# A change to a kernel

A Trainium2 kernel in Tile. Each change is traced through the code before it is run; then its result is given, and at the end why.

## The inputs

From the reference program:

~~~python
D_MODEL = 1024
BATCH = 1
SEQ = 512
DEPTH = 1
D_MIX = D_MODEL
HEAD_DIM = 64
ATTN_WIDTH = D_MIX // 2
CONV_WIDTH = D_MIX - ATTN_WIDTH
N_HEADS = ATTN_WIDTH // HEAD_DIM
N_KV_HEADS = 2
GQA_GROUP = N_HEADS // N_KV_HEADS
KV_WIDTH = N_KV_HEADS * HEAD_DIM
N_CONV_GROUPS = CONV_WIDTH // HEAD_DIM
WINDOW = 128
CONV_K = 3
IN_WIDTH = ATTN_WIDTH + 2 * KV_WIDTH + 3 * CONV_WIDTH
N_KEYS = 128
N_EXPERTS = N_KEYS * N_KEYS
PEER_HEADS = 8
PEER_TOPK = 16
D_KEY = 256
D_HALF = D_KEY // 2
PEER_CHUNK = 128
EPS = 1e-6
NEG = -1e30
DEPTH_2 = 2
N_MIXERS = 2
MLA_HEADS = 8
MLA_Q_LORA = 256
MLA_KV_LORA = 256
MLA_NOPE = 128
MLA_ROPE = 64
MLA_V = 128
ROPE_THETA = 10000.0
Q_BLOCK = 128
HGRN_HEADS = 8
HGRN_DK = D_MODEL // HGRN_HEADS
HGRN_DV = D_MODEL // HGRN_HEADS
HGRN_CHUNK = 64
D_FF = ((8 * D_MODEL // 3 + 255) // 256) * 256
D_PLE = 256
LN_EPS = 1e-5
RMS_EPS = 1e-6
DEEPNORM_ALPHA = (2 * DEPTH_2) ** 0.25
DEEPNORM_BETA = (8 * DEPTH_2) ** -0.25
_drawn_inputs = setup_inputs
def setup_inputs(seed=0):
    out = dict(first_inputs(seed))
    for name, value in second_inputs(seed + 1).items():
        if name != "x":
            out[name + "_2"] = value
    return out
def setup_inputs(seed=0):
    import zlib
    import numpy as np
    out = dict(_drawn_inputs(seed))
    spreads = {}
    factors = {'norm1_g': 3.454,
     'b_in': 3.007,
     'attn_sinks': 8.0,
     'attn_out_g': 5.021,
     'conv_out_g': 5.349,
     'b_out': 4.044,
     'norm2_g': 4.016,
     'final_g': 3.237,
     'mla_q_norm_2': 8.0,
     'mla_kv_norm_2': 8.0,
     'hgrn_lb_logits_2': 8.0,
     'hgrn_out_norm_2': 5.839}
    for name, (base, spread) in spreads.items():
        noise = np.random.default_rng([zlib.crc32(name.encode()), seed]).standard_normal(out[name].shape)
        drawn = base * np.exp(spread * noise) if base else spread * noise
        out[name] = __import__('jax').numpy.asarray(drawn.astype(out[name].dtype))
    for name, factor in factors.items():
        out[name] = (out[name] * factor).astype(out[name].dtype)
    return out
~~~

## The kernel

This version passes the check below. Parts that the changes do not touch are left out, as marked.

~~~python
import itertools
import numpy as np
import concourse.bass as bass
import concourse.tile as tile
from concourse import mybir
from concourse.masks import make_identity
F32 = mybir.dt.float32
F16 = mybir.dt.float16
F32R = mybir.dt.float32r
I32 = mybir.dt.int32
U32 = mybir.dt.uint32
AF = mybir.ActivationFunctionType
ALU = mybir.AluOpType
AX = mybir.AxisListType
PSUM = bass.MemoryType.PSUM
DRAM = bass.MemoryType.DRAM
def _kn(w, ncol):
    K, N = w.shape
    return np.ascontiguousarray(
        w.reshape(K // 128, 128, N // ncol, ncol).transpose(2, 1, 0, 3)
    ).reshape(N // ncol, 128, K // 128 * ncol)
def _kh(w, kk):
    K, N = w.shape
    return np.ascontiguousarray(
        w.reshape(K // 128 // kk, kk, 128, N // 512, 512).transpose(3, 0, 2, 1, 4)
    ).reshape(N // 512, K // 128 // kk, 128, kk * 512)
_COLS = [
# ... lines 28 to 33 left out
_ROWS = ["gate1", "gate2", "b_out", "final_g", "ln_mix_g0", "ln_mix_b0", "ln_ffn_g0", "ln_ffn_b0",
         "ln_mix_g1", "ln_mix_b1", "ln_ffn_g1", "ln_ffn_b1"]
_LEVELS = (64, 32, 16, 8, 4, 2, 1)
_ALPHA = float(np.float32(4.0 ** 0.25))
_COLAT = {}
# ... lines 39 to 42 left out
_NCOLS = _n
_WIN_PERM = np.concatenate(
# ... lines 45 to 50 left out
def _layout(i):
    f = np.float32
    L = {}
    b_ada = i["b_ada"].reshape(6, 1024)
    vec = {
# ... lines 56 to 63 left out
        "inv_freq": np.tile((10000.0 ** (-np.arange(0, 64, 2) / 64.0)).astype(f), 4),
# ... lines 65 to 123 left out
    sq, tq = q, np.arange(128)[None, :]
# ... lines 125 to 130 left out
class _Kernel:
    def __init__(self, tc, a, dbg=None):
        self.tc, self.nc, self.a, self.dbg = tc, tc.nc, a, dbg or (lambda *x: None)
    def col(self, name, j=0, n=1):
        o = _COLAT[name][0] + j
        return self.cols[:, o:o + n]
    def bcast_row(self, pool, src, n, name, tag=None, bufs=1):
        t = pool.tile([128, n], F32, tag=tag or name, name=name, bufs=bufs)
        self.nc.sync.dma_start(t, bass.AP(tensor=src.tensor, offset=src.offset, ap=[[0, 128], [1, n]]))
        return t
    def brow(self, pool, name, bufs=5):
        return self.bcast_row(pool, self.a["rows"][_ROWS.index(name)], 1024, "brow", "b4", bufs)
    def split(self, full, h, l, eng="act"):
        nc = self.nc
        if eng == "act":
            nc.scalar.activation(h, full, AF.Copy)
        else:
            nc.vector.tensor_copy(h, full)
        nc.vector.tensor_tensor(l, full, h.bitcast(F32), ALU.subtract)
    def wload(self, src):
        n = src.shape[-1]
        raw = self.wpool.tile([128, n], F32, tag="raw", name="raw", bufs=4)
        self.nc.sync.dma_start(raw, src)
        wh = self.wpool.tile([128, n], F32R, tag="wh", name="wh", bufs=5)
        wl = self.wpool.tile([128, n], F32R, tag="wl", name="wl", bufs=5)
        self.split(raw, wh, wl)
        return wh, wl
    def mm3(self, out, A, B, first, last):
        nc = self.nc
        nc.tensor.matmul(out, A[0], B[0], start=first, stop=False)
        nc.tensor.matmul(out, A[0], B[1], start=False, stop=False)
        nc.tensor.matmul(out, A[1], B[0], start=False, stop=last)
    def gemm_fm(self, xs, chunks, consume):
        K = len(xs)
        for c, src in enumerate(chunks):
            wh, wl = self.wload(src)
            wh = wh.rearrange("p (k n) -> p k n", k=K)
            wl = wl.rearrange("p (k n) -> p k n", k=K)
            for m in range(wh.shape[2] // 128):
                ps = self.psa.tile([128, 512], F32, tag="a", name="psa")
                s = slice(m * 128, m * 128 + 128)
                for k in range(K):
                    self.mm3(ps, (wh[:, k, s], wl[:, k, s]), xs[k], k == 0, k == K - 1)
                consume(c * (wh.shape[2] // 128) + m, ps)
    def gemm_tm(self, xs, halves, consume):
        K = len(xs)
        for n, chunks in enumerate(halves):
            ws = []
            for src in chunks:
                wh, wl = self.wload(src)
                wh = wh.rearrange("p (k n) -> p k n", n=512)
                wl = wl.rearrange("p (k n) -> p k n", n=512)
                ws += [(wh[:, k, :], wl[:, k, :]) for k in range(wh.shape[1])]
            for t in range(4):
                ps = self.psv.tile([128, 512], F32, tag="v", name="psv")
                s = slice(t * 128, t * 128 + 128)
                for k in range(K):
                    self.mm3(ps, (xs[k][0][:, s], xs[k][1][:, s]), ws[k], k == 0, k == K - 1)
                consume(n, t, ps)
    def rstd(self, out, ss, scale, eps_tile):
        self.nc.scalar.activation(out, ss, AF.Sqrt, bias=eps_tile, scale=scale)
        self.nc.vector.reciprocal(out, out)
    def to_fm(self, xn, A, B, n=8):
        nc = self.nc
        xs = []
        for k in range(n):
            pt = self.pst.tile([128, 512], F32, tag="t", name="pt")
            for t in range(4):
                nc.tensor.transpose(pt[:, t * 128:(t + 1) * 128], xn[t][:, k * 128:(k + 1) * 128],
                                    self.ident)
            full = self.work.tile([128, 512], F32, tag="full", name="full", bufs=2)
            h = self.xpool.tile([128, 512], F32R, tag="xh", name="xh", bufs=8)
            l = self.xpool.tile([128, 512], F32R, tag="xl", name="xl", bufs=8)
            if A is None:
                nc.vector.tensor_copy(full, pt)
                nc.scalar.activation(h, pt, AF.Copy)
            elif B is None:
                nc.vector.tensor_scalar(full, pt, A[:, k:k + 1], None, ALU.mult)
                nc.scalar.activation(h, pt, AF.Copy, scale=A[:, k:k + 1])
            else:
                nc.vector.tensor_scalar(full, pt, A[:, k:k + 1], B[:, k:k + 1], ALU.mult, ALU.add)
                nc.scalar.activation(h, pt, AF.Identity, bias=B[:, k:k + 1], scale=A[:, k:k + 1])
            nc.vector.tensor_tensor(l, full, h.bitcast(F32), ALU.subtract)
            xs.append((h, l))
        return xs
    def rms_tokens(self, x, pool, d=1024, eps=None):
        nc = self.nc
        xn = []
        for t in range(4):
            j = self.work.tile([128, d], F32, tag="sq", name="sq", bufs=1)
            ss = self.small.tile([128, 1], F32, tag="ss", name="ss", bufs=4)
            nc.scalar.activation(j, x[t], AF.Square, accum_out=ss)
            r = self.small.tile([128, 1], F32, tag="r", name="r", bufs=4)
            self.rstd(r, ss, 1.0 / d, self.eps6)
            o = pool.tile([128, d], F32, tag="b4", name="xn", bufs=5)
            nc.vector.tensor_scalar(o, x[t], r, None, ALU.mult)
            xn.append(o)
        return xn
    def ada_acc(self, s, pool, bufs=5):
        nc = self.nc
        acc = pool.tile([128, 1024], F32, tag="b4", name="acc", bufs=bufs)
        for k in range(8):
            w = self.wpool.tile([128, 1024], F32, tag="raw", name="rawa", bufs=4)
            nc.sync.dma_start(w, self.a["w_ada"][s, k])
            if k == 0:
                nc.vector.tensor_scalar(acc, w, self.sc[:, 0:1], None, ALU.mult)
            else:
                nc.vector.scalar_tensor_tensor(acc, w, self.sc[:, k:k + 1], acc, ALU.mult, ALU.add)
            if k < 7:
                yield
        self.acc = acc
    def ada_col(self, s, bias, out, pool, plus=0.0, bufs=5):
        nc = self.nc
        yield from self.ada_acc(s, pool, bufs)
        pt = self.pst.tile([128, 512], F32, tag="t", name="ptc")
        for j in range(8):
            nc.tensor.matmul(pt[:, j:j + 1], self.acc[:, j * 128:(j + 1) * 128], self.ones[:, 0:1])
        nc.vector.scalar_tensor_tensor(out, pt[:, 0:8], plus, self.col(bias, 0, 8), ALU.add, ALU.add)
        yield
    def ada_row(self, s, brow, out, pool, bufs=5):
        nc = self.nc
        yield from self.ada_acc(s, pool, bufs)
        nc.sync.dma_start(out, bass.AP(tensor=self.a["rows"].tensor,
                                       offset=self.a["rows"][_ROWS.index(brow)].offset,
                                       ap=[[0, 128], [1, 1024]]))
        for h in range(2):
            pt = self.pst.tile([128, 512], F32, tag="t", name="ptr")
            nc.tensor.matmul(pt, self.ones, self.acc[:, h * 512:(h + 1) * 512])
            c = slice(h * 512, h * 512 + 512)
            nc.vector.tensor_tensor(out[:, c], pt, out[:, c], ALU.add)
        yield
    def mixer0(self):
        tc, nc, a = self.tc, self.nc, self.a
        with tc.tile_pool(name="m0", bufs=1) as p:
            xt = []
            for t in range(4):
                x = self.res.tile([128, 1024], F32, tag="res", name="x", bufs=4)
                nc.sync.dma_start(x, a["x"][t * 128:(t + 1) * 128, :])
                xt.append(x)
            self.sc = self.const.tile([128, 8], F32, name="sc")
            nc.scalar.activation(self.sc, self.col("c", 0, 8), AF.Silu)
            swmask = p.tile([128, 256], F32, name="swmask")
            nc.sync.dma_start(swmask, a["k_swmask"])
            blk = p.tile([128, 128], F32, name="blk")
            nc.sync.dma_start(blk, a["k_blk64"])
            sinks = self.bcast_row(p, a["sinks"], 8, "sinks")
            ada = {n: p.tile([128, 8], F32, name=n) for n in ("s1p", "B1", "s2p", "B2")}
            ada["gate1"] = p.tile([128, 1024], F32, name="gate1")
            for _ in self.ada_col(1, "b_scale1", ada["s1p"], p, plus=1.0):
                pass
            A1 = self.const.tile([128, 8], F32, name="A1")
# ... lines 282 to 292 left out
            for j in range(4):
                mixh.append(p.tile([128, 512], F32R, name=f"mixh{j}"))
                mixl.append(p.tile([128, 512], F32R, name=f"mixl{j}"))
            vt = p.tile([128, 4, 128], F32, name="vt")
            def consume(n, ps):
                b = self.col("b_in", n)
                next(later, None)
                next(later, None)
                if n < 5:
                    o = p.tile([128, 512], F32, name=f"qk{n}")
                    nc.scalar.activation(o, ps, AF.Identity, bias=b)
                    qk[n] = o
                elif n == 5:
                    o = p.tile([128, 512], F32, tag="cv0", name="vfm", bufs=2)
                    nc.scalar.activation(o, ps, AF.Identity, bias=b)
                    pt = self.pst.tile([128, 512], F32, tag="t", name="ptv")
                    for t in range(4):
                        nc.tensor.transpose(pt[:, t * 128:(t + 1) * 128], o[:, t * 128:(t + 1) * 128],
                                            self.ident)
                    nc.vector.tensor_copy(vt.rearrange("p a b -> p (a b)"), pt)
                    for blkn in range(4):
                        self.sw_block(p, blkn, qk, vt, swmask, sinks, oall)
                else:
                    j, g = divmod(n - 6, 3)
                    if g < 2:
                        o = p.tile([128, 512], F32, tag=f"cv{g}", name=f"cv{g}", bufs=2)
                        nc.scalar.activation(o, ps, AF.Identity, bias=b)
                        conv_in[g] = o
                        return
                    z = p.tile([128, 514], F32, tag="z", name="z", bufs=2)
                    nc.vector.memset(z[:, 0:2], 0.0)
                    nc.vector.scalar_tensor_tensor(z[:, 2:514], ps, b, conv_in[1], ALU.add, ALU.mult)
                    cw = [self.col("conv_w", i * 4 + j) for i in range(3)]
                    o = p.tile([128, 512], F32, tag="cvo", name="cvo", bufs=2)
                    nc.vector.tensor_scalar(o, z[:, 0:512], cw[0], None, ALU.mult)
                    nc.vector.scalar_tensor_tensor(o, z[:, 1:513], cw[1], o, ALU.mult, ALU.add)
                    nc.vector.scalar_tensor_tensor(o, z[:, 2:514], cw[2], o, ALU.mult, ALU.add)
                    nc.vector.tensor_tensor(o, o, conv_in[0], ALU.mult)
                    sq = p.tile([128, 512], F32, tag="cvs", name="cvs", bufs=1)
                    nc.scalar.activation(sq, o, AF.Square)
                    pt = self.pst.tile([128, 512], F32, tag="t", name="ptms")
                    nc.tensor.matmul(pt, blk, sq)
                    r = p.tile([128, 512], F32, tag="cvr", name="cvr", bufs=2)
                    nc.scalar.activation(r, pt, AF.Sqrt, bias=self.eps6, scale=1.0 / 64)
                    nc.vector.reciprocal(r, r)
                    nc.vector.scalar_tensor_tensor(o, o, self.col("conv_out_g", j), r, ALU.mult, ALU.mult)
                    self.split(o, mixh[j], mixl[j])
            oall = p.tile([128, 4, 512], F32, name="oall")
# ... lines 341 to 343 left out
            bo = self.brow(p, "b_out")
            nc.vector.tensor_tensor(bo, bo, gate1, ALU.mult)
            for t in range(4):
                nc.gpsimd.tensor_tensor(xt[t], xt[t], bo, ALU.add)
            x1 = xt
            def consume2(n, t, ps):
                s = slice(n * 512, n * 512 + 512)
                tmp = self.work.tile([128, 512], F32, tag="full", name="wo", bufs=2)
                nc.vector.tensor_tensor(tmp, ps, gate1[:, s], ALU.mult)
                nc.vector.tensor_tensor(x1[t][:, s], x1[t][:, s], tmp, ALU.add)
            self.gemm_tm(mix,
                         [[a["w_out"][n, c] for c in range(4)] for n in range(2)], consume2)
            A2 = self.const.tile([128, 8], F32, name="A2")
# ... lines 357 to 361 left out
    def sw_block(self, p, n, qk, vt, swmask, sinks, oall):
        nc = self.nc
        W = 128 if n == 0 else 256
        lo = max(0, (n - 1) * 128)
        nb = W // 128
        po = self.psv.tile([128, 512], F32, tag="v", name="po")
        for g in range(2):
            b = g * 64
            sk = sinks[:, g * 4:g * 4 + 4]
            S = p.tile([128, 4, 256], F32, tag="b4", name="S", bufs=5)
            for h in range(4):
                pt = self.pst.tile([128, 512], F32, tag="t", name="pts")
# ... lines 374 to 376 left out
            m = self.small.tile([128, 4], F32, tag="m4", name="m4", bufs=2)
            nc.vector.tensor_reduce(m, S[:, :, :W], AX.X, ALU.max)
            nc.vector.tensor_tensor(m, m, sk, ALU.max)
            nm = self.small.tile([128, 4], F32, tag="nm4", name="nm4", bufs=2)
            nc.vector.tensor_scalar(nm, m, -1.0, None, ALU.mult)
            es = self.small.tile([128, 4], F32, tag="es4", name="es4", bufs=2)
            nc.vector.tensor_tensor(es, sk, m, ALU.subtract)
            nc.scalar.activation(es, es, AF.Exp)
            sm = self.small.tile([128, 4], F32, tag="sm4", name="sm4", bufs=2)
# ... lines 386 to 390 left out
            for h in range(4):
                pt = self.pst.tile([128, 512], F32, tag="t", name="ptt")
                for j in range(nb):
                    nc.tensor.transpose(pt[:, j * 128:(j + 1) * 128], S[:, h, j * 128:(j + 1) * 128], self.ident)
                et = p.tile([128, 256], F32, tag="et", name="et", bufs=3)
# ... lines 396 to 403 left out
    def sw_finish(self, p, oall):
        nc = self.nc
        out = []
        ss = self.small.tile([128, 32], F32, name="ss32")
        for n in range(4):
            sq = p.tile([128, 1024], F32, tag="b4", name="osq", bufs=5)
            nc.scalar.activation(sq[:, 0:512], oall[:, n, :], AF.Square)
            nc.vector.tensor_reduce(ss[:, n * 8:(n + 1) * 8], sq[:, 0:512].rearrange("p (h d) -> p h d", d=64), AX.X, ALU.add)
        self.rstd(ss, ss, 1.0 / 64, self.eps6)
        o3 = oall.rearrange("p n (h d) -> p (n h) d", d=64)
        nc.vector.tensor_tensor(o3, o3, ss[:, :, None].to_broadcast([128, 32, 64]), ALU.mult)
        for j in range(4):
            pt = self.pst.tile([128, 512], F32, tag="t", name="pto")
            for n in range(4):
                nc.tensor.transpose(pt[:, n * 128:(n + 1) * 128], oall[:, n, j * 128:(j + 1) * 128], self.ident)
            g = self.col("attn_out_g", j)
            full = self.work.tile([128, 512], F32, tag="full", name="fullo", bufs=2)
            nc.vector.tensor_scalar(full, pt, g, None, ALU.mult)
            h = self.xpool.tile([128, 512], F32R, tag="xh", name="xh", bufs=8)
            l = self.xpool.tile([128, 512], F32R, tag="xl", name="xl", bufs=8)
            self.split(full, h, l)
            out.append((h, l))
        return out
    def expert_in(self, e2):
        wh, wl = self.wload(self.a["peer_u"][e2])
        ps = self.psa.tile([128, 512], F32, tag="a", name="psu")
        for k in range(8):
            s = slice(k * 128, k * 128 + 128)
            self.mm3(ps, (wh[:, s], wl[:, s]), self.xs2[k], k == 0, k == 7)
        return ps
    def top16(self, v, i, s):
        nc = self.nc
        for r in range(2):
            e = slice(r * 8, r * 8 + 8)
            nc.vector.max(v[:, e], s)
            nc.vector.max_index(i[:, e], v[:, e], s)
            if r == 0:
                nc.vector.match_replace(s, v[:, e], s, -3.0e38)
    def peer_route(self, p, G, early):
        nc, a = self.nc, self.a
        iota = p.tile([128, 128], F32, name="iota")
        nc.gpsimd.iota(iota, pattern=[[1, 128]], base=0, channel_multiplier=0,
                       allow_small_or_imprecise_dtypes=True)
        iota16 = p.tile([128, 128], F16, name="iota16")
        nc.vector.tensor_copy(iota16, iota)
        I = [p.tile([128, 4, 8, 16], U32, name=f"i{h}") for h in range(2)]
        SC = p.tile([128, 4, 8, 16], F32, name="SC")
        CI = p.tile([128, 4, 8, 16], U32, name="CI")
        qT = {}
        def consume(n, ps):
            if n % 2 == 0:
                qT["k"] = p.tile([128, 2, 128], F32, tag="keys", name="keys", bufs=2)
                nc.sync.dma_start(qT["k"].rearrange("p a b -> p (a b)"), a["keys"][:, n * 128:(n + 2) * 128])
            o = p.tile([128, 512], F32, tag="qT", name="qT", bufs=2)
            nc.scalar.activation(o, ps, AF.Copy)
            pt = self.pst.tile([128, 512], F32, tag="t", name="ptsc")
            for t in range(4):
                nc.tensor.matmul(pt[:, t * 128:(t + 1) * 128], o[:, t * 128:(t + 1) * 128], qT["k"][:, n % 2, :])
            sc = p.tile([128, 4, 128], F32, tag="sc", name="sc", bufs=4)
            nc.scalar.activation(sc.rearrange("p a b -> p (a b)"), pt, AF.Copy)
            qT[n] = sc
            if n % 2 == 0:
                return
            h = n // 2
            for t in range(4):
                if t % 2 == 0:
                    early()
                V = [self.small.tile([128, 16], F32, tag=f"v{x}", name=f"v{x}", bufs=2) for x in range(2)]
                for x in range(2):
                    self.top16(V[x], I[x][:, t, h, :], qT[n - 1 + x][:, t, :])
                cand = p.tile([128, 16, 16], F32, tag="cand", name="cand", bufs=2)
                nc.vector.tensor_tensor(cand, V[0][:, :, None].to_broadcast([128, 16, 16]),
                                        V[1][:, None, :].to_broadcast([128, 16, 16]), ALU.add)
                self.top16(SC[:, t, h, :], CI[:, t, h, :], cand.rearrange("p a b -> p (a b)"))
        self.gemm_fm(self.xs2, [a["w_query"][c] for c in range(16)], consume)
        for t in range(4):
            sc = SC[:, t]
            g = p.tile([128, 8, 16], F32, tag="g", name="g", bufs=2)
            nc.vector.tensor_tensor(g, sc, sc[:, :, 0:1].to_broadcast([128, 8, 16]), ALU.subtract)
            nc.scalar.activation(g, g, AF.Exp)
            sm = self.small.tile([128, 8], F32, tag="gs", name="gs", bufs=2)
# ... lines 485 to 488 left out
            for x in range(2):
                ii = p.tile([128, 8, 16], F32, tag=f"if{x}", name=f"if{x}", bufs=1)
                nc.vector.tensor_copy(ii, I[x][:, t])
                ai = p.tile([128, 8, 16], U32, tag="ai", name="ai", bufs=2)
# ... lines 493 to 496 left out
                af = p.tile([128, 8, 16], F32, tag="af", name="af", bufs=2)
                nc.vector.tensor_copy(af, ai)
                e = p.tile([128, 8, 16], F32, tag=f"e{x}", name=f"e{x}", bufs=2)
                early()
                for hh in range(2):
                    hs = slice(hh * 4, hh * 4 + 4)
                    eq = p.tile([128, 64, 16], F32, tag="eq", name="eq", bufs=1)
# ... lines 504 to 512 left out
            pt = self.pst.tile([128, 512], F32, tag="t", name="ptr")
            for n, src in enumerate((es[0], es[1], g)):
                nc.tensor.transpose(pt[:, n * 128:(n + 1) * 128], src.rearrange("p h k -> p (h k)"), self.ident)
            eT = p.tile([128, 256], F32, tag="eT", name="eT", bufs=2)
            nc.vector.tensor_copy(eT, pt[:, 0:256])
            g14 = p.tile([128, 128], F32, tag="g14", name="g14", bufs=2)
            nc.vector.tensor_scalar(g14, pt[:, 256:384], 16384.0, None, ALU.mult)
            g16 = p.tile([128, 128], F16, tag="g16", name="g16", bufs=2)
            nc.vector.tensor_copy(g16, g14)
            gh = p.tile([128, 128], F32, tag="gh", name="gh", bufs=2)
            nc.vector.tensor_copy(gh, g16)
            nc.vector.tensor_tensor(g14, g14, gh, ALU.subtract)
            for c in range(4):
                gt = p.tile([128, 128, 32], F32, tag="gt", name="gt", bufs=2)
                for q in range(8):
                    if q % 2 == 0:
                        early()
                    pg = self.psv.tile([128, 4, 128], F32, tag="v", name="pg")
                    for r in range(4):
                        tk = c * 32 + q * 4 + r
                        o1 = p.tile([128, 128], F16, tag="o1", name="o1", bufs=8)
                        o2 = p.tile([128, 2, 128], F16, tag="o2", name="o2", bufs=8)
                        nc.vector.tensor_scalar(o1, iota16, eT[:, tk:tk + 1], None, ALU.is_equal)
                        e2 = eT[:, 128 + tk:129 + tk]
                        if tk % 2:
                            o3 = p.tile([128, 128], F16, tag="o3", name="o3", bufs=4)
# ... lines 539 to 549 left out
    def peer(self):
        tc, nc, a = self.tc, self.nc, self.a
        NE = 92
        with tc.tile_pool(name="peerd", bufs=1, space=DRAM) as pd:
            G = [pd.tile([128, 4096], F32, name=f"G{c}") for c in range(16)]
            AD = [pd.tile([128, 512], F32, name=f"AD{e}") for e in range(NE)]
            todo = list(range(NE))
            with tc.tile_pool(name="p1", bufs=1) as p:
                def early():
                    if not todo:
                        return
                    e2 = todo.pop(0)
                    ga = p.tile([128, 512], F32, tag="ga", name="ga", bufs=2)
                    nc.scalar.activation(ga, self.expert_in(e2), AF.Gelu)
                    nc.sync.dma_start(AD[e2], ga)
# ... lines 565 to 567 left out
            with tc.tile_pool(name="p2", bufs=1) as p:
                acc = [p.tile([128, 1024], F32, name=f"acc{t}") for t in range(4)]
                groups = list(range(NE, 128, 4)) + list(range(0, NE, 4))
                for gi, e0 in enumerate(groups):
                    g = p.tile([128, 16, 4, 32], F32, tag="g", name="g", bufs=2)
# ... lines 573 to 576 left out
                    for e in range(4):
                        e2 = e0 + e
                        ga = p.tile([128, 512], F32, tag="ga", name="ga", bufs=3)
                        if e2 < NE:
                            nc.sync.dma_start(ga, AD[e2])
                        else:
                            nc.scalar.activation(ga, self.expert_in(e2), AF.Gelu)
                        nc.vector.tensor_tensor(ga.rearrange("p (c t) -> p c t", t=32),
                                                ga.rearrange("p (c t) -> p c t", t=32), g[:, :, e, :], ALU.mult)
                        h = p.tile([128, 512], F32R, tag="wgh", name="wgh", bufs=8)
                        l = p.tile([128, 512], F32R, tag="wgl", name="wgl", bufs=8)
                        self.split(ga, h, l)
                        ws.append((h, l))
                    if gi == 2:
                        gate2 = p.tile([128, 1024], F32, name="gate2")
                        gsteps = self.ada_row(5, "gate2", gate2, p, 1)
                    if gi >= 2:
                        next(gsteps, None)
                    vs = [self.wload(a["peer_v"][e0 + e]) for e in range(4)]
                    for t in range(4):
                        s = slice(t * 128, t * 128 + 128)
                        for n in range(2):
                            c = slice(n * 512, n * 512 + 512)
                            ps = self.psv.tile([128, 512], F32, tag="v", name="psv")
# ... lines 601 to 612 left out
    def ln_tokens(self, z):
        nc = self.nc
        for t in range(4):
            st = self.small.tile([128, 2, 6], F32, tag="bn", name="bn", bufs=4)
            for h in range(2):
                nc.vector.bn_stats(st[:, h], z[t][:, h * 512:(h + 1) * 512])
            mv = self.small.tile([128, 2], F32, tag="mv", name="mv", bufs=4)
            nc.vector.bn_aggr(mv, st)
            r = self.small.tile([128, 1], F32, tag="r", name="r", bufs=4)
            self.rstd(r, mv[:, 1:2], 1.0, self.eps5)
            nc.vector.tensor_scalar(z[t], z[t], mv[:, 0:1], r, ALU.subtract, ALU.mult)
        return z
    def affine(self, p, zn, g, b, bufs=5):
        nc = self.nc
        gr = self.brow(p, g, bufs)
        br = self.brow(p, b, bufs) if b else None
        y = []
        for t in range(4):
            o = self.res.tile([128, 1024], F32, tag="res", name="y", bufs=4)
            nc.gpsimd.tensor_tensor(o, zn[t], gr, ALU.mult)
            if b:
                nc.gpsimd.tensor_tensor(o, o, br, ALU.add)
            y.append(o)
        return y
    def proj_ln(self, p, ks, w, y):
        nc = self.nc
        z = [p.tile([128, 1024], F32, tag="b4", name="z", bufs=5) for _ in range(4)]
        def consume(n, t, ps):
            s = slice(n * 512, n * 512 + 512)
            nc.vector.scalar_tensor_tensor(z[t][:, s], y[t][:, s], _ALPHA, ps, ALU.mult, ALU.add)
        self.gemm_tm(ks, [[self.a[w][n, c] for c in range(4)] for n in range(2)], consume)
        return self.ln_tokens(z)
    def mla(self):
        tc, nc, a = self.tc, self.nc, self.a
        with tc.tile_pool(name="mla", bufs=1) as p:
            xn = self.rms_tokens(self.x1, p)
            xs = self.to_fm(xn, self.col("final_g", 0, 8), None)
            y = self.affine(p, xn, "final_g", None)
            for t in range(4):
                self.dbg("xf", y[t], t)
            causal = p.tile([128, 128], F32, name="causal")
            nc.sync.dma_start(causal, a["k_causal"])
            cos, sin = self.rope_tables(p)
            cn = [p.tile([128, 512], F32, tag="cn", name="cn", bufs=4) for _ in range(4)]
            def cdown(n, t, ps):
                for x in range(2):
                    v = ps[:, x * 256:(x + 1) * 256]
                    j = self.work.tile([128, 1024], F32, tag="sq", name="sq", bufs=1)
                    ss = self.small.tile([128, 1], F32, tag="ss", name="ss", bufs=4)
                    nc.scalar.activation(j[:, :256], v, AF.Square, accum_out=ss)
                    r = self.small.tile([128, 1], F32, tag="r", name="r", bufs=4)
                    self.rstd(r, ss, 1.0 / 256, self.eps6)
                    nc.vector.tensor_scalar(cn[t][:, x * 256:(x + 1) * 256], v, r, None, ALU.mult)
            self.gemm_tm(xs, [[a["w_down"][0, c] for c in range(4)]], cdown)
            hold = {}
            def rope(out):
                def f(ps, part):
                    o = p.tile([128, 512], F32, tag=f"rp{part}", name="rp", bufs=2)
                    nc.vector.tensor_tensor(o, ps, cos if part == 0 else sin, ALU.mult)
                    hold[part] = o
                    if part:
                        nc.vector.tensor_tensor(out, hold[0], o, ALU.add)
                return f
            kr = p.tile([128, 512], F32, name="kr")
            self.gemm_fm(xs, [a["w_krope"][c] for c in range(2)], lambda n, ps: rope(kr)(ps, n))
            cs = self.to_fm(cn, self.col("qkv_norm", 0, 4), None, n=4)
            qn = [p.tile([128, 512], F32, name=f"qn{h}") for h in range(8)]
            kn = [p.tile([128, 512], F32, name=f"kn{h}") for h in range(8)]
            qr = [p.tile([128, 512], F32, name=f"qr{h}") for h in range(4)]
            v = [p.tile([128, 1024], F32, tag="b4", name="v", bufs=5) for t in range(4)]
            def cuv(n, t, ps):
                nc.scalar.activation(v[t][:, n * 512:(n + 1) * 512], ps, AF.Copy)
            self.gemm_tm(cs[2:], [[a["w_uv"][n, 0]] for n in range(2)], cuv)
            def cuk(n, ps):
                nc.scalar.activation(kn[n], ps, AF.Copy)
            self.gemm_fm(cs[2:], [a["w_uk"][c] for c in range(2)], cuk)
            def cuq(n, ps):
                if n < 8:
                    nc.scalar.activation(qn[n], ps, AF.Copy)
                else:
                    rope(qr[(n - 8) // 2])(ps, n % 2)
            self.gemm_fm(cs[:2], [a["w_uq"][c] for c in range(4)], cuq)
            os = []
            sc = float(np.float32(192.0 ** -0.5))
            for h in range(8):
                rb = (h % 2) * 64
                po = self.psv.tile([128, 512], F32, tag="v", name="po")
                for i in range(4):
                    W = (i + 1) * 128
                    q = slice(i * 128, W)
                    ps = self.psa.tile([128, 512], F32, tag="a", name="pss")
# ... lines 704 to 707 left out
                    m = self.small.tile([128, 1], F32, tag="mx", name="mx", bufs=4)
                    nc.vector.tensor_reduce(m, ps[:, :W], AX.X, ALU.max)
                    nc.vector.tensor_scalar(m, m, -sc, None, ALU.mult)
                    E = p.tile([128, 512], F32, tag="cn", name="E", bufs=4)
                    l = self.small.tile([128, 1], F32, tag="l", name="l", bufs=4)
# ... lines 713 to 715 left out
                    pt = self.pst.tile([128, 512], F32, tag="t", name="pte")
                    for j in range(i + 1):
                        nc.tensor.transpose(pt[:, j * 128:(j + 1) * 128], E[:, j * 128:(j + 1) * 128], self.ident)
                    et = p.tile([128, 512], F32, tag="rp0", name="et", bufs=2)
# ... lines 720 to 723 left out
                hh = self.xpool.tile([128, 512], F32R, tag="xh", name="xh", bufs=8)
                ll = self.xpool.tile([128, 512], F32R, tag="xl", name="xl", bufs=8)
# ... lines 726 to 732 left out
    def rope_tables(self, p):
        nc, a = self.nc, self.a
        pi_ = p.tile([128, 512], I32, tag="cn", name="posi", bufs=4)
        nc.sync.dma_start(pi_, bass.AP(tensor=a["pos"].tensor, offset=a["pos"].offset, ap=[[0, 128], [1, 512]]))
        sign = self.small.tile([128, 1], F32, name="sign", bufs=1)
        nc.sync.dma_start(sign, a["k_sign"])
        ang = p.tile([128, 512], F32, tag="cn", name="ang", bufs=4)
        nc.vector.tensor_copy(ang, pi_)
        nc.vector.tensor_scalar(ang, ang, self.col("inv_freq"), None, ALU.mult)
        k = p.tile([128, 512], F32, tag="cn", name="kk", bufs=4)
# ... lines 743 to 752 left out
        sin = p.tile([128, 512], F32, name="sin")
        nc.scalar.activation(sin, ang, AF.Sin)
        nc.vector.tensor_scalar(sin, sin, sign, None, ALU.mult)
        cos = p.tile([128, 512], F32, name="cos")
# ... lines 757 to 760 left out
    def ffn_ple(self, j, last):
        tc, nc, a = self.tc, self.nc, self.a
        with tc.tile_pool(name="ffn", bufs=1) as p:
            y, xs = self.y, self.xs
            z = [p.tile([128, 1024], F32, name=f"z{t}") for t in range(4)]
            for f0 in range(0, 22, 4):
# ... lines 767 to 769 left out
                def cgu(n, ps):
                    if n % 2 == 0:
                        hold["g"] = p.tile([128, 512], F32, tag="sg", name="sg", bufs=2)
                        nc.scalar.activation(hold["g"], ps, AF.Silu)
                        return
                    g = hold["g"]
                    nc.vector.tensor_tensor(g, g, ps, ALU.mult)
                    h = p.tile([128, 512], F32R, tag="ah", name="ah", bufs=8)
                    l = p.tile([128, 512], F32R, tag="al", name="al", bufs=8)
                    self.split(g, h, l)
                    act.append((h, l))
                self.gemm_fm(xs, [a[f"ffn_in{j}"][c] for f in fs for c in (2 * f, 2 * f + 1)], cgu)
                vs = [self.wload(a[f"ffn_dn{j}"][f]) for f in fs]
                for t in range(4):
                    s = slice(t * 128, t * 128 + 128)
                    for n in range(2):
                        c = slice(n * 512, n * 512 + 512)
                        ps = self.psv.tile([128, 512], F32, tag="v", name="psd")
# ... lines 788 to 795 left out
            for k in range(2):
                raw = p.tile([128, 512], F32, tag="sg", name="pT", bufs=2)
                nc.sync.dma_start(raw, a[f"pT{j}"][k])
                h = p.tile([128, 512], F32R, tag="ah", name="ph", bufs=8)
                l = p.tile([128, 512], F32R, tag="al", name="pl", bufs=8)
                self.split(raw, h, l)
                ps2.append((h, l))
            pp = [p.tile([128, 1024], F32, name=f"pp{t}") for t in range(4)]
            def cp(n, t, ps):
                nc.scalar.activation(pp[t][:, n * 512:(n + 1) * 512], ps, AF.Copy)
            self.gemm_tm(ps2, [[a[f"ple_p{j}"][n, 0]] for n in range(2)], cp)
            self.ln_tokens(z)
            gs = self.to_fm(z, self.col(f"ln_ffn_g{j}", 0, 8), self.col(f"ln_ffn_b{j}", 0, 8))
            y = self.affine(p, z, f"ln_ffn_g{j}", f"ln_ffn_b{j}", 2)
            for t in range(4):
                self.dbg(f"lnf{j}", y[t], t)
            def cg(n, t, ps):
                s = slice(n * 512, n * 512 + 512)
                g = p.tile([128, 512], F32, tag="sg", name="sgm", bufs=2)
                nc.scalar.activation(g, ps, AF.Sigmoid)
                nc.vector.tensor_tensor(g, g, pp[t][:, s], ALU.mult)
                nc.vector.tensor_tensor(y[t][:, s], y[t][:, s], g, ALU.add)
                if last:
                    nc.sync.dma_start(a["out"][t * 128:(t + 1) * 128, s], y[t][:, s])
# ... lines 820 to 823 left out
    def hgrn(self):
        tc, nc, a = self.tc, self.nc, self.a
        with tc.tile_pool(name="hg", bufs=1) as p:
            y = self.y
            lb = self.small.tile([128, 8], F32, name="lb", bufs=1)
            om = self.small.tile([128, 8], F32, name="om", bufs=1)
            t0 = self.small.tile([128, 8], F32, name="lt0", bufs=1)
            t1 = self.small.tile([128, 8], F32, name="lt1", bufs=1)
# ... lines 832 to 844 left out
            masks = p.tile([128, 8, 128], I32, name="masks")
            nc.sync.dma_start(masks.rearrange("p a b -> p (a b)"), a["k_levels"])
            xs = self.to_fm(y, None, None)
            v = [p.tile([128, 1024], F32, name=f"hv{t}") for t in range(4)]
            def cv(n, t, ps):
                nc.scalar.activation(v[t][:, n * 512:(n + 1) * 512], ps, AF.Copy)
            self.gemm_tm(xs, [[a["w_hv"][n, c] for c in range(4)] for n in range(2)], cv)
            o = [p.tile([128, 1024], F32, tag="b4", name="ho", bufs=5) for t in range(4)]
            ss = self.small.tile([128, 4, 8], F32, name="hss", bufs=1)
            T = lambda tag, n=2: p.tile([128, 512], F32, tag=tag, name=tag, bufs=n)
            hold = {}
            def cfq(n, ps):
                h = n // 2
                if n % 2 == 0:
# ... lines 859 to 866 left out
                    G = T("G")
# ... lines 868 to 877 left out
            sgate = [p.tile([128, 1024], F32, name=f"hgt{t}") for t in range(4)]
            def cgate(n, t, ps):
                nc.scalar.activation(sgate[t][:, n * 512:(n + 1) * 512], ps, AF.Silu)
# ... lines 881 to 892 left out
    def hgrn_head(self, p, T, h, q, k, G, v, o, ss, masks):
        nc = self.nc
        A = T("A")
# ... lines 896 to 898 left out
        for li, m in enumerate(_LEVELS):
            nb = 512 // (2 * m)
            D = T("D")
# ... lines 902 to 909 left out
            pt = self.pst.tile([128, 512], F32, tag="t", name="pl")
# ... lines 911 to 915 left out
        D = T("D")
        nc.vector.tensor_tensor(D, q, k, ALU.mult)
        pt = self.pst.tile([128, 512], F32, tag="t", name="pd")
# ... lines 919 to 921 left out
        D = T("D")
# ... lines 923 to 927 left out
        pt = self.pst.tile([128, 512], F32, tag="t", name="pk")
# ... lines 929 to 933 left out
        et = self.small.tile([128, 4], F32, tag="et4", name="et4", bufs=2)
# ... lines 935 to 937 left out
        po = self.psv.tile([128, 512], F32, tag="v", name="pho")
        S = None
        for c in range(4):
# ... lines 941 to 944 left out
            if c < 3:
                pn = self.pst.tile([128, 512], F32, tag="t", name="pS")
                nc.tensor.matmul(pn[:, :128], kT[:, s], v[c][:, hs])
                Sn = p.tile([128, 128], F32, tag="S", name="S", bufs=3)
# ... lines 949 to 952 left out
                S = Sn
        sq = T("D")
# ... lines 955 to 958 left out
    def run(self, stop=99):
        tc, nc, a = self.tc, self.nc, self.a
        from contextlib import ExitStack
        with ExitStack() as st:
            E = st.enter_context
            self.const = E(tc.tile_pool(name="const", bufs=1))
            self.small = E(tc.tile_pool(name="small", bufs=2))
            self.work = E(tc.tile_pool(name="work", bufs=2))
            self.wpool = E(tc.tile_pool(name="wring", bufs=3))
            self.xpool = E(tc.tile_pool(name="xs", bufs=8))
            self.res = E(tc.tile_pool(name="res", bufs=4))
            self.psa = E(tc.tile_pool(name="psa", bufs=3, space=PSUM))
            self.psv = E(tc.tile_pool(name="psv", bufs=3, space=PSUM))
            self.pst = E(tc.tile_pool(name="pst", bufs=2, space=PSUM))
            self.ident = self.const.tile([128, 128], F32, name="ident")
            make_identity(nc, self.ident)
            self.ones = self.const.tile([128, 128], F32, name="ones")
            nc.vector.memset(self.ones, 1.0)
            self.eps6 = self.const.tile([128, 1], F32, name="eps6")
            nc.vector.memset(self.eps6, 1e-6)
            self.eps5 = self.const.tile([128, 1], F32, name="eps5")
            nc.vector.memset(self.eps5, 1e-5)
            self.cols = self.const.tile([128, _NCOLS], F32, name="cols")
# ... lines 982 to 990 left out
_OUTS = [((1, 512, 1024), np.float32)]
def kernel(**inputs):
# ... lines 993 to 997 left out
    for name, v in arrays.items():
        a[name[3:]] = nc.dram_tensor(name, v.shape, mybir.dt.from_np(v.dtype), kind="ExternalInput").ap()
    a["out"] = nc.dram_tensor("out", (512, 1024), F32, kind="ExternalOutput").ap()
# ... lines 1001 to 1005 left out
~~~

## The check

Each version is built for the chip and then run in the instruction-level simulator with its race detector on. The run must end, and the outputs must be finite and agree with the reference within bounds. A version can fail by a data race, a semaphore race, a deadlock, NaN or inf, wrong values, a read of memory that it has not written, or a refusal by the build. The simulator fills memory that was never written with NaN and refuses most reads of bytes that still belong to an earlier tile. Tile gives a tile its slot at its first write; tiles of one tag take their slots in the order in which the code first writes them, while other ready work may be reordered; a deadlock over slots is found when the kernel is built. The race detector takes semaphore waits and drains, with what follows from them, as order. Queue order serves between TensorE's matmuls and transposes, except in the row-tile case below; on another engine it does not order a compute instruction's write after an earlier compute instruction's read, whatever the distance. It also counts as data races, when nothing orders them, two engines on one PSUM bank and 32-partition quadrant, reads included; two matmuls from different row tiles of one tiling mode into one bank and quadrant; and two Pool instructions in which different Q7 cores both read or both write the same 16 partitions, the cores being counted from each operand's start partition. A wait on an engine's compute instruction covers its earlier compute instructions. Most reads of SBUF or PSUM bytes last written under another tensor's name are refused, padding included.

## Change 1, to the kernel above

~~~diff
--- before.py
+++ after.py
@@ -138,8 +138,8 @@
         t = pool.tile([128, n], F32, tag=tag or name, name=name, bufs=bufs)
         self.nc.sync.dma_start(t, bass.AP(tensor=src.tensor, offset=src.offset, ap=[[0, 128], [1, n]]))
         return t
-    def brow(self, pool, name, bufs=5):
-        return self.bcast_row(pool, self.a["rows"][_ROWS.index(name)], 1024, "brow", "b4", bufs)
+    def brow(self, pool, name, tag="row", bufs=1):
+        return self.bcast_row(pool, self.a["rows"][_ROWS.index(name)], 1024, "brow", tag, bufs)
     def split(self, full, h, l, eng="act"):
         nc = self.nc
         if eng == "act":
@@ -222,15 +222,15 @@
             nc.scalar.activation(j, x[t], AF.Square, accum_out=ss)
             r = self.small.tile([128, 1], F32, tag="r", name="r", bufs=4)
             self.rstd(r, ss, 1.0 / d, self.eps6)
-            o = pool.tile([128, d], F32, tag="b4", name="xn", bufs=5)
+            o = pool.tile([128, d], F32, tag="b4", name="xn", bufs=4)
             nc.vector.tensor_scalar(o, x[t], r, None, ALU.mult)
             xn.append(o)
         return xn
-    def ada_acc(self, s, pool, bufs=5):
-        nc = self.nc
-        acc = pool.tile([128, 1024], F32, tag="b4", name="acc", bufs=bufs)
+    def ada_acc(self, s, pool):
+        nc = self.nc
+        acc = pool.tile([128, 1024], F32, tag="acc", name="acc", bufs=1)
         for k in range(8):
-            w = self.wpool.tile([128, 1024], F32, tag="raw", name="rawa", bufs=4)
+            w = pool.tile([128, 1024], F32, tag="rawa", name="rawa", bufs=2)
             nc.sync.dma_start(w, self.a["w_ada"][s, k])
             if k == 0:
                 nc.vector.tensor_scalar(acc, w, self.sc[:, 0:1], None, ALU.mult)
@@ -239,17 +239,17 @@
             if k < 7:
                 yield
         self.acc = acc
-    def ada_col(self, s, bias, out, pool, plus=0.0, bufs=5):
-        nc = self.nc
-        yield from self.ada_acc(s, pool, bufs)
+    def ada_col(self, s, bias, out, pool, plus=0.0):
+        nc = self.nc
+        yield from self.ada_acc(s, pool)
         pt = self.pst.tile([128, 512], F32, tag="t", name="ptc")
         for j in range(8):
             nc.tensor.matmul(pt[:, j:j + 1], self.acc[:, j * 128:(j + 1) * 128], self.ones[:, 0:1])
         nc.vector.scalar_tensor_tensor(out, pt[:, 0:8], plus, self.col(bias, 0, 8), ALU.add, ALU.add)
         yield
-    def ada_row(self, s, brow, out, pool, bufs=5):
-        nc = self.nc
-        yield from self.ada_acc(s, pool, bufs)
+    def ada_row(self, s, brow, out, pool):
+        nc = self.nc
+        yield from self.ada_acc(s, pool)
         nc.sync.dma_start(out, bass.AP(tensor=self.a["rows"].tensor,
                                        offset=self.a["rows"][_ROWS.index(brow)].offset,
                                        ap=[[0, 128], [1, 1024]]))
@@ -319,7 +319,7 @@
                         nc.scalar.activation(o, ps, AF.Identity, bias=b)
                         conv_in[g] = o
                         return
-                    z = p.tile([128, 514], F32, tag="z", name="z", bufs=2)
+                    z = p.tile([128, 514], F32, tag="z", name="z", bufs=1)
                     nc.vector.memset(z[:, 0:2], 0.0)
                     nc.vector.scalar_tensor_tensor(z[:, 2:514], ps, b, conv_in[1], ALU.add, ALU.mult)
                     cw = [self.col("conv_w", i * 4 + j) for i in range(3)]
@@ -332,7 +332,7 @@
                     nc.scalar.activation(sq, o, AF.Square)
                     pt = self.pst.tile([128, 512], F32, tag="t", name="ptms")
                     nc.tensor.matmul(pt, blk, sq)
-                    r = p.tile([128, 512], F32, tag="cvr", name="cvr", bufs=2)
+                    r = p.tile([128, 512], F32, tag="cvr", name="cvr", bufs=1)
                     nc.scalar.activation(r, pt, AF.Sqrt, bias=self.eps6, scale=1.0 / 64)
                     nc.vector.reciprocal(r, r)
                     nc.vector.scalar_tensor_tensor(o, o, self.col("conv_out_g", j), r, ALU.mult, ALU.mult)
@@ -341,7 +341,7 @@
             self.gemm_fm(xs, [a["w_in"][c] for c in range(18)], consume)
             mix = self.sw_finish(p, oall) + list(zip(mixh, mixl))
             gate1 = ada["gate1"]
-            bo = self.brow(p, "b_out")
+            bo = self.brow(p, "b_out", "b4", 4)
             nc.vector.tensor_tensor(bo, bo, gate1, ALU.mult)
             for t in range(4):
                 nc.gpsimd.tensor_tensor(xt[t], xt[t], bo, ALU.add)
@@ -368,7 +368,7 @@
         for g in range(2):
             b = g * 64
             sk = sinks[:, g * 4:g * 4 + 4]
-            S = p.tile([128, 4, 256], F32, tag="b4", name="S", bufs=5)
+            S = p.tile([128, 4, 256], F32, tag="b4", name="S", bufs=4)
             for h in range(4):
                 pt = self.pst.tile([128, 512], F32, tag="t", name="pts")
                 nc.tensor.matmul(pt[:, :W], qk[h][b:b + 64, n * 128:(n + 1) * 128], qk[4][b:b + 64, lo:lo + W])
@@ -406,7 +406,7 @@
         out = []
         ss = self.small.tile([128, 32], F32, name="ss32")
         for n in range(4):
-            sq = p.tile([128, 1024], F32, tag="b4", name="osq", bufs=5)
+            sq = p.tile([128, 1024], F32, tag="b4", name="osq", bufs=4)
             nc.scalar.activation(sq[:, 0:512], oall[:, n, :], AF.Square)
             nc.vector.tensor_reduce(ss[:, n * 8:(n + 1) * 8], sq[:, 0:512].rearrange("p (h d) -> p h d", d=64), AX.X, ALU.add)
         self.rstd(ss, ss, 1.0 / 64, self.eps6)
@@ -589,7 +589,7 @@
                         ws.append((h, l))
                     if gi == 2:
                         gate2 = p.tile([128, 1024], F32, name="gate2")
-                        gsteps = self.ada_row(5, "gate2", gate2, p, 1)
+                        gsteps = self.ada_row(5, "gate2", gate2, p)
                     if gi >= 2:
                         next(gsteps, None)
                     vs = [self.wload(a["peer_v"][e0 + e]) for e in range(4)]
@@ -622,21 +622,20 @@
             self.rstd(r, mv[:, 1:2], 1.0, self.eps5)
             nc.vector.tensor_scalar(z[t], z[t], mv[:, 0:1], r, ALU.subtract, ALU.mult)
         return z
-    def affine(self, p, zn, g, b, bufs=5):
-        nc = self.nc
-        gr = self.brow(p, g, bufs)
-        br = self.brow(p, b, bufs) if b else None
-        y = []
+    def affine(self, p, zn, g, b):
+        nc = self.nc
+        r = self.brow(p, g)
+        y = [self.res.tile([128, 1024], F32, tag="res", name="y", bufs=4) for _ in range(4)]
         for t in range(4):
-            o = self.res.tile([128, 1024], F32, tag="res", name="y", bufs=4)
-            nc.gpsimd.tensor_tensor(o, zn[t], gr, ALU.mult)
-            if b:
-                nc.gpsimd.tensor_tensor(o, o, br, ALU.add)
-            y.append(o)
+            nc.gpsimd.tensor_tensor(y[t], zn[t], r, ALU.mult)
+        if b:
+            r = self.brow(p, b)
+            for t in range(4):
+                nc.gpsimd.tensor_tensor(y[t], y[t], r, ALU.add)
         return y
     def proj_ln(self, p, ks, w, y):
         nc = self.nc
-        z = [p.tile([128, 1024], F32, tag="b4", name="z", bufs=5) for _ in range(4)]
+        z = [p.tile([128, 1024], F32, tag="b4", name="z", bufs=4) for _ in range(4)]
         def consume(n, t, ps):
             s = slice(n * 512, n * 512 + 512)
             nc.vector.scalar_tensor_tensor(z[t][:, s], y[t][:, s], _ALPHA, ps, ALU.mult, ALU.add)
@@ -679,7 +678,7 @@
             qn = [p.tile([128, 512], F32, name=f"qn{h}") for h in range(8)]
             kn = [p.tile([128, 512], F32, name=f"kn{h}") for h in range(8)]
             qr = [p.tile([128, 512], F32, name=f"qr{h}") for h in range(4)]
-            v = [p.tile([128, 1024], F32, tag="b4", name="v", bufs=5) for t in range(4)]
+            v = [p.tile([128, 1024], F32, tag="b4", name="v", bufs=4) for t in range(4)]
             def cuv(n, t, ps):
                 nc.scalar.activation(v[t][:, n * 512:(n + 1) * 512], ps, AF.Copy)
             self.gemm_tm(cs[2:], [[a["w_uv"][n, 0]] for n in range(2)], cuv)
@@ -806,7 +805,7 @@
             self.gemm_tm(ps2, [[a[f"ple_p{j}"][n, 0]] for n in range(2)], cp)
             self.ln_tokens(z)
             gs = self.to_fm(z, self.col(f"ln_ffn_g{j}", 0, 8), self.col(f"ln_ffn_b{j}", 0, 8))
-            y = self.affine(p, z, f"ln_ffn_g{j}", f"ln_ffn_b{j}", 2)
+            y = self.affine(p, z, f"ln_ffn_g{j}", f"ln_ffn_b{j}")
             for t in range(4):
                 self.dbg(f"lnf{j}", y[t], t)
             def cg(n, t, ps):
@@ -849,7 +848,7 @@
             def cv(n, t, ps):
                 nc.scalar.activation(v[t][:, n * 512:(n + 1) * 512], ps, AF.Copy)
             self.gemm_tm(xs, [[a["w_hv"][n, c] for c in range(4)] for n in range(2)], cv)
-            o = [p.tile([128, 1024], F32, tag="b4", name="ho", bufs=5) for t in range(4)]
+            o = [p.tile([128, 1024], F32, tag="b4", name="ho", bufs=4) for t in range(4)]
             ss = self.small.tile([128, 4, 8], F32, name="hss", bufs=1)
             T = lambda tag, n=2: p.tile([128, 512], F32, tag=tag, name=tag, bufs=n)
             hold = {}
~~~

### Trace

1. The hunks, in order.
 - `brow`: its signature becomes tag "row", bufs=1. It was tag "b4" with a bufs argument.
 - `rms_tokens`: `xn` keeps tag b4, with 4 slots instead of 5.
 - `ada_acc`: `acc` moves from b4 to its own tag "acc" with one slot, and `rawa` moves from `wpool` tag raw to tag "rawa" with two slots in the caller's pool.
 - `ada_col` and `ada_row`: they lose bufs.
 - `mixer0`: `z` goes from 2 slots to 1 and `cvr` from 2 to 1. `bo` asks for tag b4 with bufs=4.
 - `sw_block` `S` and `sw_finish` `osq`: b4 with 4 slots.
 - `peer`: the `ada_row` call drops its 1.
 - `affine`: one row tile at a time, all four multiplies, then all four adds. The four `y` handles are made first.
 - `proj_ln` `z`, `mla` `v`, `hgrn` `ho`: b4 with 4 slots. The `ffn_ple` call drops its 2.
 - No PSUM tile, shape or index of an access changes.

2. Calls against signatures. The printed callers are `self.ada_acc(s, pool)`, `self.ada_col(1, "b_scale1", ada["s1p"], p, plus=1.0)`, `self.ada_row(5, "gate2", gate2, p)`, `self.brow(p, "b_out", "b4", 4)`, `self.brow(p, g)`, `self.brow(p, b)`, `self.affine(p, xn, "final_g", None)` and the four-argument ffn call. All bind. Callers in the left-out parts of `mixer0`, `mla` and `hgrn` are not visible and are not guessed at.

3. `acc` with one slot. Can a second `acc` be wanted while the first is held? Trip k=0 makes the first write, `tensor_scalar(acc, w, ...)`. Trips 1 to 7 update it in place, and the matmuls on `self.acc` follow in the same generator before its final yield. For `s1p` the generator is exhausted by `for _ in`. The later ones advance through `next(later, None)`, one generator object. Its construction is left out, but `self.acc` is a single attribute, read in the same resume that runs trip 7. Nothing is suspended between `self.acc = acc` and the matmuls, since `if k < 7: yield` skips the last trip. A following k=0 write waits for the matmuls through the slot release. In `peer` only one generator exists.

4. `rawa` with two slots. The k=0 DMA takes slot 0 and k=1 slot 1. k=2 needs slot 0, whose only reader is the k=0 `tensor_scalar`, already traced. k=7 takes slot 1 after k=5's multiply-add. Each tile is fully written by a [128,1024] DMA before its read. Moving it leaves `raw` in `wpool` to `wload` alone, still with four slots, and each `raw` is freed by `split`.

5. `z` with one slot. On j=0, memset of columns 0:2 and the write of 2:514 cover all 514 columns. Three DVE reads follow, the last being `z[:, 2:514], cw[2]`. On j=1 the memset wants the same slot, after those reads in the code. Queue order on Vector does not order that write after the read. The slot release depends on every accessor, and Tile emits the wait. j=3 repeats this. No `z` outlives its `consume` call.

6. `cvr` with one slot. ScalarE writes `r`, Vector reciprocates it, and the last read is the multiply into `o`. The next ScalarE `Sqrt` waits across engines on that release. `cvs` already runs in this pattern, and the chain through `pt` does not need a second `r`.

7. b4 in `mixer0` with four slots. `xn` fills slots 0 to 3. Must all four be free before `S`? Their readers are the transposes of `to_fm`, which produce the xs that the projection consumes, so they finish without any `S`. Each `sw_block` then writes two `S` tiles, one per g, and their readers close within the loop over h, so eight `S` tiles rotate through four slots. `osq` n=0..3 follow, each freed by its `tensor_reduce`. `bo` takes the next slot after an `osq` is reduced. `bo` is read by the `gpsimd` adds, and no later b4 tile in the printed lines of this pool depends on them in reverse. No cycle is found.

8. b4 in `mla`. Four `xn` are read by `to_fm` and by the Pool multiplies of `affine`. `v[0]` is first written in `cuv`, after both in the code. Those multiplies need `res` slots, held by x1, whose printed last read is `rms_tokens`. The row tile now has its own tag, so it does not ask for a b4 slot. `v` is read by the attention. `proj_ln` `z` follows once the heads have supplied `ks`, so each `z` can take a `v` slot.

9. b4 in `hgrn`. Four `ho` tiles precede the four `z` of `proj_ln`. The lines between them are left out. `z` is first written by `consume`, which needs a product over all `ks`. If those come from `ho`, the slots are released before the wait matters.

10. `affine` with one row slot. Both rows are full 1024-column broadcasts. The gain row's DMA is followed by four multiplies, then the bias row's DMA. Is the gain row still needed when the bias lands? Its four readers stand before `r = self.brow(p, b)`, so the DMA waits for all of them and none waits for the bias. Making `y` early reserves nothing: `y[t]` gets its slot at its own multiply, in order 0,1,2,3. The old `y` tiles were read by `proj_ln` or the ffn before this. In-place adds read the product on Pool from the same start partition, and Tile tracks the dependence. Operands are SBUF tiles, so the Trainium skill's PSUM page, which bars GpSimd from PSUM, is respected. The arithmetic per element is unchanged.

11. Space in `mixer0`, in bytes per partition. The Trainium skill's SBUF page leaves about 208 KiB.
 - Shared: wring 57,344; xs 32,768; res 16,384; work 8,192. Sum 114,688.
 - Printed `small` tags come to about 2,080. `const` is about 1,200 plus `cols`, whose width is left out.
 - Pool m0: swmask 1,024, blk 512, sinks and four [128,8] tiles 160, gate1 4,096, mixh/mixl 16,384, vt 2,048, qk 10,240, cv0/cv1 8,192, z 2,080, cvo 4,096, cvs 2,048, cvr 2,048, oall 8,192, et 3,072, b4 16,384, acc 4,096, rawa 8,192. Sum 92,864.
 - Total: 210,832 plus `cols` and anything left out, about 2,000 bytes short of the limit. The net growth is 4 KiB: +8,192 rawa, about −2,080 z, −2,048 cvr, b4 and acc cancelling. `cols` at 200 columns would take 800. It fits on the printed lines, with little margin.

12. Space elsewhere. Pool p2: acc 16,384, g 16,384, ga 6,144, wgh/wgl 32,768, gate2 4,096, acc 4,096, rawa 8,192, together 88,064. With the shared 117,968 that is 206,032, so about 6.8 KB remain for `cols` and unseen tiles. The tag "acc" is distinct from the names acc0 to acc3. In `mla` and `hgrn` b4 loses 4 KiB and row adds 4 KiB. `ffn` shrinks by 4 KiB.

13. Weighing. Every smaller ring closes on readers traced before the next writer, and values are unchanged. No race, unwritten read or slot cycle was found. The riskiest new access is the bias row's DMA into the single "row" slot, closed by the release after the four `nc.gpsimd.tensor_tensor(y[t], zn[t], r, ALU.mult)`. The remaining doubt is a build refusal for space in `mixer0`, which the printed sum does not reach. The forecast is a pass.

Verdict before the run: it passes the check (chance of passing: 82 in 100).

### Result

The version passed the check.

## Why change 1 passed

A near version deadlocked:

~~~text
DeadlockException: Deadlock detected!
Tile brow_18172 (needed by I-18173, InstDMACopy from kernel.py::139) is waiting for a slot of tag 'b4' of pool 'mla' (bufs=4); all of that tag's slots are held by xn_18058, xn_18066, xn_18074, xn_18082.
Tile psv_18560 (needed by I-18561, InstMatmult from kernel.py::160) is waiting for a slot of tag 'v' of pool 'psv' (bufs=3); all of that tag's slots are held by psv_18536, psv_18544, psv_18552.
[cut]
~~~

From that version to this one:

~~~diff
--- before.py
+++ after.py
@@ -139,6 +139,6 @@
         self.nc.sync.dma_start(t, bass.AP(tensor=src.tensor, offset=src.offset, ap=[[0, 128], [1, n]]))
         return t
-    def brow(self, pool, name, bufs=4):
-        return self.bcast_row(pool, self.a["rows"][_ROWS.index(name)], 1024, "brow", "b4", bufs)
+    def brow(self, pool, name, tag="row", bufs=1):
+        return self.bcast_row(pool, self.a["rows"][_ROWS.index(name)], 1024, "brow", tag, bufs)
     def split(self, full, h, l, eng="act"):
         nc = self.nc
@@ -342,5 +342,5 @@
             mix = self.sw_finish(p, oall) + list(zip(mixh, mixl))
             gate1 = ada["gate1"]
-            bo = self.brow(p, "b_out", 4)
+            bo = self.brow(p, "b_out", "b4", 4)
             nc.vector.tensor_tensor(bo, bo, gate1, ALU.mult)
             for t in range(4):
@@ -623,15 +623,14 @@
             nc.vector.tensor_scalar(z[t], z[t], mv[:, 0:1], r, ALU.subtract, ALU.mult)
         return z
-    def affine(self, p, zn, g, b, bufs=4):
-        nc = self.nc
-        gr = self.brow(p, g, bufs)
-        br = self.brow(p, b, bufs) if b else None
-        y = []
+    def affine(self, p, zn, g, b):
+        nc = self.nc
+        r = self.brow(p, g)
+        y = [self.res.tile([128, 1024], F32, tag="res", name="y", bufs=4) for _ in range(4)]
         for t in range(4):
-            o = self.res.tile([128, 1024], F32, tag="res", name="y", bufs=4)
-            nc.gpsimd.tensor_tensor(o, zn[t], gr, ALU.mult)
-            if b:
-                nc.gpsimd.tensor_tensor(o, o, br, ALU.add)
-            y.append(o)
+            nc.gpsimd.tensor_tensor(y[t], zn[t], r, ALU.mult)
+        if b:
+            r = self.brow(p, b)
+            for t in range(4):
+                nc.gpsimd.tensor_tensor(y[t], y[t], r, ALU.add)
         return y
     def proj_ln(self, p, ks, w, y):
@@ -807,5 +806,5 @@
             self.ln_tokens(z)
             gs = self.to_fm(z, self.col(f"ln_ffn_g{j}", 0, 8), self.col(f"ln_ffn_b{j}", 0, 8))
-            y = self.affine(p, z, f"ln_ffn_g{j}", f"ln_ffn_b{j}", 2)
+            y = self.affine(p, z, f"ln_ffn_g{j}", f"ln_ffn_b{j}")
             for t in range(4):
                 self.dbg(f"lnf{j}", y[t], t)
~~~

The place most likely to break is `mla`. `rms_tokens` fills all four `b4` slots with `xn`, and the Pool multiplies `nc.gpsimd.tensor_tensor(y[t], zn[t], r, ALU.mult)` are the last printed readers of those tiles. Each needs the gain row loaded first. In the near version `brow` asked for tag "b4" with four slots, so the row needed a slot that only its own later readers could free. The message names this: `brow_18172` waits for `b4` of pool `mla`, all held by `xn_18058` to `xn_18082`. The `psv` line in the same message is likely a knock-on, since the cut part is not printed.

`def brow(self, pool, name, tag="row", bufs=1)`, called as `r = self.brow(p, g)`, gives the row a slot outside `b4`. The kernel before the change had five `b4` slots, four `xn` plus one row. With `b` None in that call, the second row does not arise there.

`bo` may keep `b4`, because each `osq` is last read by its `tensor_reduce`, which needs no `bo`. The rule, that a slot frees only after every accessor of its tile, comes from the message together with the code.

On a chip. No chip run of this version is shown, and a pass in the simulator leaves that open.

The trace in hindsight. Step 8 decided it: "The row tile now has its own tag, so it does not ask for a b4 slot", beside the four `xn` read by the Pool multiplies. Recounted: `mixer0` pool 92,864 bytes, total 210,832 against about 212,800, so about 2,000 remain for `cols`; pool p2 88,064, total 206,032. The pass settles the space doubt of steps 11 and 12, whose totals leave out `cols`, and the doubts on the single slots of `z`, `cvr` and `acc` and on the two slots of `rawa`. Step 13 names the bias row as the riskiest access, while the near version fell on the gain row against `xn`. Steps 2, 3 and 9 rest partly on left-out lines, as does step 7 for the readers of `S`.

To carry over. When a tag's slot count is cut to the number of tiles held at once, look for any other tile of that tag which the instructions freeing those tiles need first, and check that it has a slot elsewhere.
